# A change to a kernel

A Trainium2 kernel in Tile. Each change is traced through the code before it is run; then its result is given, and at the end why.

## The reference

~~~python
import math
import jax, jax.numpy as jnp
from jax import lax
import numpy as np
D_MODEL = 1024
BATCH = 1
SEQ = 2048
DEPTH = 1
DEC_BATCH = 8
DEC_SEQ = 1
PAST_LEN = 16384
PAGE_SIZE = 128
MIX_W = D_MODEL
GROUP_W = MIX_W // 2
RET_HEADS = 4
RET_DK = GROUP_W // RET_HEADS
RET_DV = GROUP_W // RET_HEADS
HG_HEADS = 4
HG_DK = GROUP_W // HG_HEADS
HG_DV = GROUP_W // HG_HEADS
N_IN_COLS = 8 * GROUP_W
CHUNK = 64
ROPE_BASE = 10000.0
NORM_EPS = 1e-6
kernel_name = "retention_hgrn2_parallel_heads_step"
def rmsnorm(x, g):
    xf = x.astype(jnp.float32)
    y = xf * lax.rsqrt(jnp.mean(xf * xf, axis=-1, keepdims=True) + NORM_EPS)
    return (y * g.astype(jnp.float32)).astype(x.dtype)
def head_rmsnorm(o, g):
    B, L, H, dv = o.shape
    y = o * lax.rsqrt(jnp.mean(o * o, axis=-1, keepdims=True) + NORM_EPS)
    return y.reshape(B, L, H * dv) * g.astype(jnp.float32)
def rotary(x, pos):
    half = x.shape[-1] // 2
    freqs = 1.0 / (ROPE_BASE ** (jnp.arange(half, dtype=jnp.float32) / half))
    ang = pos[:, None] * freqs[None, :]
    c = jnp.cos(ang)[None, :, None, :]
    s = jnp.sin(ang)[None, :, None, :]
    x1, x2 = x[..., :half], x[..., half:]
    return jnp.concatenate([x1 * c - x2 * s, x1 * s + x2 * c], axis=-1)
def chunked_decay_recurrence(q, k, v, logf, s0):
    B, L, H, DK = q.shape
    DV = v.shape[-1]
    C = math.gcd(L, CHUNK)
    n = L // C
    def to_chunks(a):
        return a.astype(jnp.float32).reshape(B, n, C, H, a.shape[-1]).transpose(1, 0, 3, 2, 4)
    qs, ks, vs, gs = to_chunks(q), to_chunks(k), to_chunks(v), to_chunks(logf)
    mask = jnp.tril(jnp.ones((C, C), dtype=bool))[:, :, None]
    scalar_decay = logf.shape[-1] == 1
    def step(S, inp):
        qc, kc, vc, gc = inp
        b = jnp.cumsum(gc, axis=2)
        o_inter = jnp.einsum('bhtd,bhdv->bhtv', qc * jnp.exp(b), S)
        diff = b[:, :, :, None, :] - b[:, :, None, :, :]
        decay = jnp.exp(jnp.where(mask, diff, -jnp.inf))
        if scalar_decay:
            A = jnp.einsum('bhtd,bhsd->bhts', qc, kc) * decay[..., 0]
        else:
            A = jnp.einsum('bhtd,bhsd,bhtsd->bhts', qc, kc, decay)
        o = o_inter + jnp.einsum('bhts,bhsv->bhtv', A, vc)
        bC = b[:, :, -1:, :]
        S_new = jnp.exp(bC[:, :, 0, :])[..., None] * S + jnp.einsum(
            'bhsd,bhsv->bhdv', kc * jnp.exp(bC - b), vc)
        return S_new, o
    S, o = lax.scan(step, s0.astype(jnp.float32), (qs, ks, vs, gs))
    o = o.transpose(1, 0, 3, 2, 4).reshape(B, L, H, DV)
    return o, S
def mixer_layer(x, pos, s_ret, s_hg, norm_g, w_in, ret_g, hg_g, lb, w_out):
    B, L, _ = x.shape
    h = rmsnorm(x, norm_g)
    p = (h @ w_in).astype(jnp.float32)
    rq, rk, rv, rg, hq, hf, hi, hgate = jnp.split(p, 8, axis=-1)
    rq = rotary(rq.reshape(B, L, RET_HEADS, RET_DK), pos)
    rk = rotary(rk.reshape(B, L, RET_HEADS, RET_DK), pos) * (RET_DK ** -0.5)
    rv = rv.reshape(B, L, RET_HEADS, RET_DV)
    log_gamma = jnp.log1p(-jnp.exp2(-5.0 - jnp.arange(RET_HEADS, dtype=jnp.float32)))
    log_gamma = jnp.broadcast_to(log_gamma[None, None, :, None], (B, L, RET_HEADS, 1))
    o_ret, s_ret_new = chunked_decay_recurrence(rq, rk, rv, log_gamma, s_ret)
    o_ret = head_rmsnorm(o_ret, ret_g) * jax.nn.silu(rg)
    lbf = lb.astype(jnp.float32)
    logf = jnp.logaddexp(jnp.log(lbf), jnp.log1p(-lbf) + jax.nn.log_sigmoid(hf))
    kin = (1.0 - lbf) * jax.nn.sigmoid(-hf)
    hq_act = jax.nn.silu(hq)
    o_hg, s_hg_new = chunked_decay_recurrence(
        hq_act.reshape(B, L, HG_HEADS, HG_DK), kin.reshape(B, L, HG_HEADS, HG_DK),
        hi.reshape(B, L, HG_HEADS, HG_DV), logf.reshape(B, L, HG_HEADS, HG_DK), s_hg)
    o_hg = head_rmsnorm(o_hg, hg_g) * jax.nn.silu(hgate)
    o_cat = jnp.concatenate([o_ret, o_hg], axis=-1).astype(x.dtype)
    y = x + o_cat @ w_out
    return y, s_ret_new.astype(s_ret.dtype), s_hg_new.astype(s_hg.dtype)
def setup_inputs(seed: int = 0) -> dict:
    key = jax.random.key(seed)
    ks = jax.random.split(key, 12)
    f32 = jnp.float32
    return {
        "x_prompt": jax.random.normal(ks[0], (BATCH, SEQ, D_MODEL), f32),
        "x_sample": jax.random.normal(ks[1], (DEC_BATCH, DEC_SEQ, D_MODEL), f32),
        "state_ret": 0.3 * jax.random.normal(ks[2], (DEPTH, DEC_BATCH, RET_HEADS, RET_DK, RET_DV), f32),
        "state_hgrn": 0.3 * jax.random.normal(ks[3], (DEPTH, DEC_BATCH, HG_HEADS, HG_DK, HG_DV), f32),
        "norm_g": 1.0 + 0.01 * jax.random.normal(ks[4], (DEPTH, D_MODEL), f32),
        "w_in": jax.random.normal(ks[5], (DEPTH, D_MODEL, N_IN_COLS), f32) * D_MODEL ** -0.5,
        "ret_norm_g": 1.0 + 0.01 * jax.random.normal(ks[6], (DEPTH, GROUP_W), f32),
        "hg_norm_g": 1.0 + 0.01 * jax.random.normal(ks[7], (DEPTH, GROUP_W), f32),
        "hg_lb": 0.5 * jax.random.normal(ks[8], (DEPTH + 1, GROUP_W), f32),
        "w_out": jax.random.normal(ks[9], (DEPTH, 2 * GROUP_W, D_MODEL), f32) * (2 * GROUP_W) ** -0.5 * 0.5,
        "final_norm_g": 1.0 + 0.01 * jax.random.normal(ks[10], (D_MODEL,), f32),
    }
def reference(x_prompt, x_sample, state_ret, state_hgrn, norm_g, w_in, ret_norm_g, hg_norm_g,
              hg_lb, w_out, final_norm_g):
    Bp, Lp, _ = x_prompt.shape
    Bs, Ls, _ = x_sample.shape
    pos_prompt = jnp.arange(Lp, dtype=jnp.float32)
    pos_sample = PAST_LEN + jnp.arange(Ls, dtype=jnp.float32)
    lb_all = jnp.cumsum(jax.nn.softmax(hg_lb.astype(jnp.float32), axis=0), axis=0)
    hp, hs = x_prompt, x_sample
    rp_list, hp_list, rs_list, hs_list = [], [], [], []
    for l in range(DEPTH):
        zero_ret = jnp.zeros((Bp, RET_HEADS, RET_DK, RET_DV), state_ret.dtype)
        zero_hg = jnp.zeros((Bp, HG_HEADS, HG_DK, HG_DV), state_hgrn.dtype)
        hp, r_p, g_p = mixer_layer(hp, pos_prompt, zero_ret, zero_hg, norm_g[l], w_in[l],
                                   ret_norm_g[l], hg_norm_g[l], lb_all[l], w_out[l])
        hs, r_s, g_s = mixer_layer(hs, pos_sample, state_ret[l], state_hgrn[l], norm_g[l], w_in[l],
                                   ret_norm_g[l], hg_norm_g[l], lb_all[l], w_out[l])
        rp_list.append(r_p); hp_list.append(g_p); rs_list.append(r_s); hs_list.append(g_s)
    y_prompt = rmsnorm(hp, final_norm_g)
    y_sample = rmsnorm(hs, final_norm_g)
    new_ret_prompt = jnp.stack(rp_list, axis=0)
    new_hgrn_prompt = jnp.stack(hp_list, axis=0)
    new_ret_sample = jnp.stack(rs_list, axis=0)
    new_hgrn_sample = jnp.stack(hs_list, axis=0)
    return (y_prompt, y_sample, new_ret_prompt, new_hgrn_prompt, new_ret_sample, new_hgrn_sample)
_drawn_inputs = setup_inputs
def setup_inputs(seed=0):
    import zlib
    import numpy as np
    out = dict(_drawn_inputs(seed))
    spreads = {}
    factors = {'norm_g': 11.37, 'ret_norm_g': 63.413, 'hg_norm_g': 62.221, 'final_norm_g': 33.311}
    for name, (base, spread) in spreads.items():
        noise = np.random.default_rng([zlib.crc32(name.encode()), seed]).standard_normal(out[name].shape)
        drawn = base * np.exp(spread * noise) if base else spread * noise
        out[name] = __import__('jax').numpy.asarray(drawn.astype(out[name].dtype))
    for name, factor in factors.items():
        out[name] = (out[name] * factor).astype(out[name].dtype)
    return out
~~~

## The kernel

This version passes the check below. Parts that the changes do not touch are left out, as marked.

~~~python
from contextlib import ExitStack
import numpy as np
import concourse.bass as bass
import concourse.tile as tile
from concourse import mybir
from concourse._compat import with_exitstack
from concourse.masks import make_identity
F32 = mybir.dt.float32
F32R = mybir.dt.float32r
U8 = mybir.dt.uint8
AF = mybir.ActivationFunctionType
ALU = mybir.AluOpType
PSUM = bass.MemoryType.PSUM
DRAM = bass.MemoryType.DRAM
P = 128
D = 1024
KT = D // P
T = 2048
HALF = T // 2
NB = 8
NH = 4
CH = HALF // P
GW = 512
EPS = 1e-6
KSCALE = P ** -0.5
GAMMA = [1.0 - 2.0 ** (-5 - h) for h in range(NH)]
# ... lines 27 to 34 left out
def step_kernel(ctx, tc, a, out):
    nc = tc.nc
    pe, act, dve, pool, sp = nc.tensor, nc.scalar, nc.vector, nc.gpsimd, nc.sync
    const = ctx.enter_context(tc.tile_pool(name="const", bufs=1))
    sm = ctx.enter_context(tc.tile_pool(name="sm", bufs=2))
    xp = ctx.enter_context(tc.tile_pool(name="xp", bufs=1))
    wp = ctx.enter_context(tc.tile_pool(name="wp", bufs=3))
    rawp = ctx.enter_context(tc.tile_pool(name="rawp", bufs=6))
    ps_pj = ctx.enter_context(tc.tile_pool(name="ps_pj", bufs=2, space=PSUM))
    ps_lv = ctx.enter_context(tc.tile_pool(name="ps_lv", bufs=2, space=PSUM))
    ps_o = ctx.enter_context(tc.tile_pool(name="ps_o", bufs=2, space=PSUM))
    ps_tr = ctx.enter_context(tc.tile_pool(name="ps_tr", bufs=2, space=PSUM))
    dr = ctx.enter_context(tc.tile_pool(name="dr", bufs=1, space=DRAM))
    o_dram = dr.tile([8, P, T], F32, tag="o_dram", name="o_dram")
    d_dram = dr.tile([8, NB, P], F32, tag="d_dram", name="d_dram")
    vd_dram = dr.tile([2, NB, GW], F32, tag="vd_dram", name="vd_dram")
    vg_dram = [
        [[dr.tile([CH, P, GW], F32, tag=f"{x}{n}{ty}", name=f"{x}{n}{ty}") for ty in range(2)] for n in range(2)]
        for x in ("v_dram", "qg_dram", "kg_dram")
    ]
    qt_dram = dr.tile([2 * CH, P, GW], F32, tag="qt_dram", name="qt_dram")
    dg_dram = dr.tile([8, NB, P], F32, tag="dg_dram", name="dg_dram")
    a_dram = [dr.tile([P, KT, 2 * P], F32, tag=f"a_dram{p}", name=f"a_dram{p}") for p in range(8)]
    s_dram = [dr.tile([2, P, 2, 4, P], F32, tag=f"s_dram{p}", name=f"s_dram{p}") for p in range(8)]
    w_sums_dram = [
        {op: dr.tile([P, 4, GW], F32, tag=f"ws{n}{op}", name=f"ws{n}{op}") for op in ("T1", "T2", "T3", "T4")}
# ... lines 61 to 76 left out
    sp.dma_start(g_in, a["norm_g"])
# ... lines 78 to 84 left out
    lbd = const.tile([P, NH], F32, name="lbd")
    lb = const.tile([P, NH], F32, name="lb")
    lb1 = const.tile([P, NH], F32, name="lb1")
# ... lines 88 to 92 left out
    def rsqrt_mean(dst, src, n, eps):
        pool.tensor_scalar(dst, src, 1.0 / n, eps, op0=ALU.mult, op1=ALU.add)
        pool.tensor_tensor(dst, dst, mhalf[: dst.shape[0], : dst.shape[1]], op=ALU.pow)
    def hi_lo(h, l, src):
        act.activation(h, src, AF.Copy)
        dve.tensor_tensor(l, src, h.bitcast(F32), op=ALU.subtract)
    def split(r, name):
        h = wp.tile([P, D], F32R, tag="wh", name=name + "h")
        l = wp.tile([P, D], F32R, tag="wl", name=name + "l")
        hi_lo(h, l, r)
        return h, l
    def behind(f):
        last = {}
        for i in reversed(nc.cur_bb.bb.instructions):
            if i.engine in (dve.engine, act.engine, sp.engine) and i.engine not in last:
                last[i.engine] = i
                if len(last) == 3:
                    break
        with ExitStack() as es:
            for i in last.values():
                es.enter_context(tc.issue_after(i))
# ... lines 114 to 133 stand in the diff
    def x_alloc(blk):
        pl = x0p[0] if blk % 2 else xp
        x_cur[blk] = tuple(pl.tile([P, KT, 528], F32R, tag=f"x{t}{1 - blk % 2}", name=f"x{t}{blk}") for t in "hl")
    def x_load(blk, kp):
        r = rawp.tile([P, 2, 512], F32, tag="raw", name=f"xr{blk}{kp}")
        for j in range(2):
            sp.dma_start(
                r[:, :, j * 256 : j * 256 + 256], a_dram[2 * blk + j][:, 2 * kp : 2 * kp + 2]
            )
        return r
    def x_split(blk, kp, r):
        xh, xl = x_cur[blk]
        kk = slice(2 * kp, 2 * kp + 2)
        hi_lo(xh[:, kk, :512], xl[:, kk, :512], r)
    V_ORDER = [4, 5, 6, 7, 2, 3, 0, 1]
    TOK = V_ORDER + [1, 2, 4, 5, 3, 6, 7, 0] + list(range(8))
# ... lines 150 to 155 stand in the diff
    a21 = [[abp.tile([P, 4, P], F32R, tag=f"z{t}{n}", name=f"a21{t}{n}") for t in "hl"] for n in range(2)]
    side = [xp.tile([P, KT, 528], F32R, tag=f"x{t}1", name=f"wv_{t}") for t in "hl"]
    Bop = {}
    for n, op in enumerate(("B21", "B11")):
        Bop[op] = [
            t.rearrange("p k n -> p (k n)")[:, n * 2048 : n * 2048 + 2048].rearrange("p (k n) -> p k n", k=4)
# ... lines 162 to 168 stand in the diff
            return [t[k // 2][:, k % 2] for t in b12]
        return [t[:, k] for t in Bop[op]]
    bank_n = [0]
    def bank(shape, name, at=None):
        if at is not None:
            return ((ps_pj, ps_lv)[at]).tile(shape, F32, tag=("pj", "lv")[at], name=name)
        pl, tag = ((ps_pj, "pj"), (ps_lv, "lv"), (ps_o, "o"), (ps_tr, "tr"))[(0, 1, 2, 0, 1, 2, 3)[bank_n[0] % 7]]
        bank_n[0] += 1
        return pl.tile(shape, F32, tag=tag, name=name)
    xr = {}
    def tok_load(i):
        p = TOK[i]
        xr[i] = [rawp.tile([P, 4, 2 * P], F32, tag="raw", name=f"xr{i}{j}") for j in range(2)]
        for j, r in enumerate(xr[i]):
            src = a_dram[p] if spooled(i) else a["x_t"][p]
            sp.dma_start(r, src[:, 4 * j : 4 * j + 4])
        if spooled(i):
            sraw[i] = [rawp.tile([P, 2, 4, P], F32, tag="raw", name=f"S{n}_{i}") for n in range(2)]
            for n, r in enumerate(sraw[i]):
                sp.dma_start(r, s_dram[p][n])
# ... lines 189 to 194 left out
    def stats(i):
        p = V_ORDER[i]
        ms = sm.tile([P, 4], F32, tag="ms", name=f"ms{p}")
        for j in range(2):
            c = 2 * p + j
            for h in range(2):
                r = vq.tile([P, GW], F32, tag="xn", name=f"xn{c}{h}", bufs=2)
                sp.dma_start(r, a["x_prompt"][0, c * P : (c + 1) * P, h * GW : (h + 1) * GW])
                act.activation(r, r, AF.Square, accum_out=ms[:, 2 * h + j : 2 * h + j + 1])
        pool.tensor_tensor(ms[:, 0:2], ms[:, 0:2], ms[:, 2:4], op=ALU.add)
        rsqrt_mean(rs_all[:, 2 * p : 2 * p + 2], ms[:, 0:2], D, EPS)
    spread_to = {}
    dgs = {}
    def spread_dg(i):
        t = vq.tile([P, GW], F32, tag="rk", name=f"dg{i}")
        dgs[i] = [t[:, :P], t[:, P : 2 * P]]
        for dg, c in zip(dgs[i], (2 * TOK[i], 2 * TOK[i] + 1)):
            dve.tensor_scalar(dg, ident, rs_all[:, c : c + 1], None, op0=ALU.mult)
    def spread(i):
# ... lines 214 to 216 left out
        dst = vq.tile([P, GW], F32, tag="rq", name=f"rb{i}")[:, :256]
        act.activation(dst, pt.rearrange("p a b -> p (a b)"), AF.Copy)
        spread_to[i] = dst
    sop = {}
    def tok_ops(i):
        r0, r1 = xr[i]
        for j, r in enumerate((r0, r1)):
            if not spooled(i):
                for k in range(4):
                    kk = 4 * j + k
                    dve.scalar_tensor_tensor(
                        r[:, k], r[:, k], g_in[:, kk : kk + 1], spread_to[i], op0=ALU.mult, op1=ALU.mult
# ... lines 229 to 233 left out
            if not spooled(i):
                sp.dma_start(a_dram[TOK[i]][:, kk], r)
# ... lines 236 to 238 left out
        ta, tb = (rawp.tile([P, 2, 4, P], F32, tag="raw", name=f"S{n}_{i}") for n in range(2))
        s2, s3, s1, s4 = ta[:, 0], ta[:, 1], tb[:, 0], tb[:, 1]
        dve.tensor_tensor(s1, a21, a22, op=ALU.add)
# ... lines 242 to 245 left out
        for n, t in enumerate(sraw[i]):
            sp.dma_start(s_dram[TOK[i]][n], t)
    sraw = {}
    def s_split(i, m):
        hl = split(sraw[i][m].rearrange("p s k t -> p (s k t)"), f"s{i}{m}")
        for n, op in enumerate((("S2", "S3"), ("S1", "S4"))[m]):
            sop[i, op] = [
                x[:, n * 512 : n * 512 + 512].rearrange("p (k t) -> p k t", k=4) for x in hl
# ... lines 254 to 260 left out
    def v_out(n, c, ty, src):
        half, cc = divmod(c, CH)
        sp.dma_start(vg_dram[n][half][ty][cc], src)
# ... lines 264 to 271 left out
    def turn(dst, src, cs, name):
        x = src.rearrange("p (h two d) -> p h two d", two=2, d=64)
        y = dst.rearrange("p (h two d) -> p h two d", two=2, d=64)
        t1, t2 = (vq.tile([P, GW], F32, tag="xn", name=f"t{n}{name}", bufs=2) for n in range(2))
# ... lines 276 to 281 left out
        dve.tensor_tensor(
            t1[:np_].rearrange("p (h d) -> p h d", d=64), src.rearrange("p (h d) -> p h d", d=64), c, op=ALU.mult
        )
        dve.tensor_tensor(u[:np_, :, 1], x[:, :, 0], sn, op=ALU.mult)
        dve.scalar_tensor_tensor(u[:np_, :, 0], x[:, :, 1], -1.0, sn, op0=ALU.mult, op1=ALU.mult)
        dve.tensor_tensor(dst, t1[:np_], t2[:np_], op=ALU.add)
    def rot_load(i):
        rot[i] = vq.tile([P, 2, P], F32, tag="rot", name=f"rot{i}")
        sp.dma_start(rot[i], a["rot"][TOK[i]])
    rot = {}
    def v_pair(i, after):
        n_set = i // N_V
        ca = 2 * TOK[i]
        box, banks = {}, {}
        def keep(tag, ps):
            box[tag] = vq.tile([P, GW], F32, tag="u2" if tag == "u2" else "s1", name=f"{tag}_{i}")
            act.activation(box[tag], ps, AF.Copy)
        def emit(c, ty, ps, plus):
            key = n_set == 2 and ty == 0
            if key:
                pl, tag = (abp, "zh0") if c % 2 else (vq, "rk")
                o = pl.tile([P, GW], F32, tag=tag, name=f"rk{c}")
                rk[c] = o
            else:
                o = vq.tile([P, GW], F32, tag="vo", name=f"vo{i}{c}{ty}", bufs=3)
            src = o if plus else ps
            if plus == "p5":
                act.activation(o, ps, AF.Copy)
                dve.tensor_tensor(o, o, box[plus], op=ALU.add)
            elif plus:
                dve.tensor_tensor(o, ps, box[plus], op=ALU.add)
            elif not n_set:
                act.activation(o, ps, AF.Copy)
            if n_set and ty:
                sg = box[plus] if plus else o
# ... lines 317 to 320 left out
            if n_set == 1 and ty == 0:
                q_wait.append((c, o))
# ... lines 323 to 351 left out
    def q_flip():
        c, o = q_wait.pop()
# ... lines 354 to 413 left out
    def wg_decode_out(n):
# ... lines 415 to 419 left out
        sg = vq.tile([NB, GW], F32, tag="rg", name=f"gds{n}")
        act.activation(sg, u, AF.Sigmoid)
        dve.tensor_tensor(u, u, sg, op=ALU.mult)
# ... lines 423 to 436 left out
    def wg_fetch(m, op):
        wg_raw[op] = []
        g_sums = w_sums_dram[m]
        if op not in g_sums:
            k0, c0 = 4 * (int(op[1]) - 1), GW * (int(op[2]) - 1)
# ... lines 442 to 493 left out
    def plain_out(i, c, ty, ps):
        cc = 2 * V_ORDER[i] + c
        o = vq.tile([P, GW], F32, tag="vo", name=f"vp{cc}{ty}", bufs=3)
        act.activation(o, ps, AF.Copy, scale=rs_all[:, cc : cc + 1])
# ... lines 498 to 516 left out
    sp.dma_start(pk, a["pack"])
    dve.tensor_tensor(xs, xs, g_in.unsqueeze(2).to_broadcast([P, KT, NB]), op=ALU.mult)
# ... lines 519 to 566 left out
    act.activation(lb, lbd, AF.Sigmoid)
    act.activation(lb1, lbd, AF.Sigmoid, scale=-1.0)
# ... lines 569 to 575 left out
    heads = [slice(h * P, (h + 1) * P) for h in range(NH)]
    def r_load(c, x):
        rb_of[c, x] = vq.tile([P, GW], F32, tag="r" + x, name=f"r{x}{c}")
        src = qt_dram[c] if x == "q" else vg_dram["vg".index(x)][c // CH]["vg".index(x)][c % CH]
        sp.dma_start(rb_of[c, x], src)
    def r_flip(c):
        pt = ps_tr.tile([P, 4, P], F32, tag="tr", name=f"pkt{c}")
        for h, cc in enumerate(heads):
            pe.transpose(pt[:, h], rk[c][:, cc], ident)
        act.activation(zz["kT"], pt.rearrange("p a b -> p (a b)"), AF.Copy)
        for h, cc in enumerate(heads):
            act.activation(rk[c][:, cc], rk[c][:, cc], AF.Copy, scale=gkd[:, h : h + 1])
    def r_score(c):
        pa = ps_o.tile([P, 4, P], F32, tag="o", name=f"par{c}")
        for h, cc in enumerate(heads):
            pe.matmul(pa[:, h], zz["kT"][:, cc], rb_of[c, "q"][:, cc], start=True, stop=True)
        for h, cc in enumerate(heads):
            dve.scalar_tensor_tensor(zz["rA"][:, cc], pa[:, h], gk[:, h : h + 1], causal, op0=ALU.mult, op1=ALU.mult)
    def r_update(c):
        pu = ps_o.tile([P, 4, P], F32, tag="o", name=f"pur{c}")
        for h, cc in enumerate(heads):
            pe.matmul(pu[:, h], rk[c][:, cc], rb_of[c, "v"][:, cc], start=True, stop=True)
        rb_of[c, "u"] = pu
    def r_out(c):
        po = ps_o.tile([P, 4, P], F32, tag="o", name=f"por{c}")
        for h, cc in enumerate(heads):
            pe.matmul(po[:, h], zz["rA"][:, cc], rb_of[c, "v"][:, cc], start=True, stop=c == 0)
            if c:
                pe.matmul(po[:, h], rb_of[c, "q"][:, cc], zz["rS"][:, cc], start=False, stop=True)
        pu = rb_of[c, "u"]
        for h, cc in enumerate(heads):
            if c:
                dve.scalar_tensor_tensor(zz["rS"][:, cc], zz["rS"][:, cc], GAMMA[h] ** P, pu[:, h], op0=ALU.mult, op1=ALU.add)
            else:
                dve.tensor_copy(zz["rS"][:, cc], pu[:, h])
        o = vq.tile([P, GW], F32, tag="vo", name=f"obr{c}", bufs=3)
        ms = sm.tile([P, 4], F32, tag="oms", name=f"omr{c}")
        for h, cc in enumerate(heads):
            act.activation(o[:, cc], po[:, h], AF.Square, scale=P ** -0.5, accum_out=ms[:, h : h + 1])
        pool.tensor_tensor(ms, ms, epsg, op=ALU.add)
        pool.tensor_tensor(ms, ms, mhalf[:, :4], op=ALU.pow)
        for h, cc in enumerate(heads):
            dve.scalar_tensor_tensor(
                o[:, cc], po[:, h], ms[:, h : h + 1], rb_of[c, "g"][:, cc], op0=ALU.mult, op1=ALU.mult
            )
        rb_of[c, "o"] = o
    def r_turn(c):
        o = rb_of[c, "o"]
        pt = ps_tr.tile([P, 4, P], F32, tag="tr", name=f"potr{c}")
        for h, cc in enumerate(heads):
            pe.transpose(pt[:, h], o[:, cc], ident)
        for h, cc in enumerate(heads):
            act.activation(o[:, cc], pt[:, h], AF.Copy, scale=ng[:, h : h + 1])
        pool.dma_start(
            o_dram[:NH, :, c * P : (c + 1) * P].rearrange("h d t -> d h t"), o.rearrange("p (h t) -> p h t", t=P)
        )
    def r_last():
        sf = vq.tile([P, GW], F32, tag="vo", name="sf", bufs=3)
        for h, cc in enumerate(heads):
            dve.tensor_scalar(sf[:, cc], zz["rS"][:, cc], 1.0 / GAMMA[h], None, op0=ALU.mult)
        pool.dma_start(
            out["new_ret_prompt"][0, 0].rearrange("h d v -> d h v"), sf.rearrange("p (h v) -> p h v", v=P)
        )
    def r_steps(p):
        ca, cb = 2 * p, 2 * p - 1
        cb = min(cb, 2 * N_V - 1)
        at = {}
        def put(n, *f):
# ... lines 644 to 659 stand in the diff
        return at
    n_tok = len(TOK)
    SPLIT_AT = 3
    for i in range(2, n_tok):
        after = {n: [] for n in range(7)}
        m, j = i // N_V + 1, i % N_V
        if N_V <= i < 2 * N_V:
            after[2.5] = [q_flip]
        if N_V < i <= 2 * N_V:
            after.setdefault(0.5 if i < 2 * N_V else 2, []).append(q_flip)
        if i in (N_V, 2 * N_V):
# ... lines 671 to 700 left out
        if m < 3:
# ... lines 702 to 704 left out
            if j == 7:
                after[0] += [lambda m=m: wg_decode_out(m)]
                for n, (_, op, _) in enumerate(CHAIN):
                    after[n] = [lambda m=m, op=op: wg_fetch(m, op)] + after[n]
        if i >= N_V - 1 and j in (7, 0) and i < n_tok - 1:
            for n, (_, op, _) in enumerate(CHAIN):
                if (n + SPLIT_AT) // 7 == (j + 1) % N_V:
                    after[(n + SPLIT_AT) % 7] += [lambda op=op: behind(lambda: wg_split(op))]
        if i == n_tok - 1:
            after[0] += [w_load]
            after[1] += [lambda: x_alloc(0), lambda: x_raw.update({(0, kp): x_load(0, kp) for kp in range(4)})]
            for kp in range(4):
                after[3 + kp] += [lambda kp=kp: behind(lambda: x_split(0, kp, x_raw[0, kp]))]
            after[4] += [w_load]
        v_pair(i, after)
    ectx = ExitStack()
    rctx = ExitStack()
    pools = {}
# ... lines 723 to 730 stand in the diff
        pools["S"] = [up.tile([P, P], F32, tag=f"S{u}", name=f"S{u}") for u in range(NH)]
    SEGS = {
        0: [(0, 512, 0, 0), (512, 256, 1, 0), (768, 264, 1, 256)],
        1: [(0, 512, 2, 0), (512, 512, 3, 0)],
    }
    def seg_steps(w, half, seg, name, evac):
        t0, n, blk, b0 = seg
        box = {}
        def step(part):
            if part == 0:
                box["ps"] = ps_pj.tile([P, n], F32, tag="pj", name=f"pj{name}_{t0}")
# ... lines 742 to 753 left out
    def w_load_ahead():
        while len(w_ready) < min(w_used[0] + AHEAD, len(want)):
            w_load()
    def sub_steps(half, j, name, evac, seg_list=None):
        box = []
        def w():
            if not box:
                box.append(w_next(j))
            return box[0]
        return [seg_steps(w, half, seg, name, evac) for seg in SEGS[half]]
    def values(n, half, ty, h, g):
        v = pools["vp"].tile([P, 4, P], F32, tag="v", name=f"v{n}{half}{ty}{h}{g}")
        sp.dma_start(v, vg_dram[n][half][ty][4 * g : 4 * g + 4, :, h * P : (h + 1) * P].rearrange("c t d -> t c d"))
        return v
    def hgrn_proj(half, h):
        name = f"h{half}{h}"
        u = {}
        def alloc():
            if not u:
                for x, n, b in (("f", HALF + NB, 1), ("k", HALF + NB, 2), ("q", HALF + NB, 1), ("qt", HALF, 2)):
                    u[x] = pools["ep"].tile([P, n], F32, tag=f"u{x}", name=f"{x}{name}", bufs=b)
            return u
        def evac_f(t0, n, ps):
            f, k = alloc()["f"], u["k"]
            tt = slice(t0, t0 + n)
            xr = pools["tp"].tile([P, 512], F32, tag="tmp", name=f"fx{name}{t0}")
# ... lines 780 to 789 stand in the diff
            sg = pools["tp"].tile([P, 512], F32, tag="tmp", name=f"qs{name}{t0}")
            act.activation(sg[:, :n], ps, AF.Sigmoid)
            dve.tensor_tensor(q[:, tt], ps, sg[:, :n], op=ALU.mult)
            m = min(t0 + n, HALF)
            dve.tensor_tensor(qt[:, t0:m], q[:, t0:m], f[:, t0:m], op=ALU.mult)
        steps = [
            sub_steps(half, HF * NH + h, "f" + name, evac_f),
            sub_steps(half, HQ * NH + h, "q" + name, evac_q),
        ]
        return u, steps
    def tail_steps(half, hd, acol, qcol, vcol, kT, decay, old, eps, gcol, name, ksb, ns):
        st = pools["up"].tile([P, ns, P], F32, tag=f"st{ns}", name=f"st{name}")
        ob = {}
        def kt(g):
# ... lines 804 to 807 left out
            ksb[g] = pools["tp"].tile([P, 4, P], F32, tag="ks", name=f"ks{name}{g}", bufs=2)
            act.activation(ksb[g], pt, AF.Copy)
        def uu(g):
# ... lines 811 to 813 left out
            for j in range(4):
                c = 4 * g + j
                dst = st[:, c % ns] if c < CH - 1 else pools["S"][hd - NH]
                src = old if c == 0 else st[:, (c - 1) % ns]
                if src is None:
                    dve.tensor_copy(dst, pu[:, j])
                else:
                    dve.scalar_tensor_tensor(dst, src, decay(c), pu[:, j], op0=ALU.mult, op1=ALU.add)
        def oo(g):
# ... lines 823 to 830 left out
            for j in range(4):
                jk = pools["tp"].tile([P, P], F32, tag="jk", name=f"jk{name}{g}{j}", bufs=1)
# ... lines 833 to 835 left out
            ob[g] = pools["tp"].tile([P, 4, P], F32, tag="ob", name=f"ob{name}{g}", bufs=2)
            for j in range(4):
                dve.scalar_tensor_tensor(
                    ob[g][:, j], po[:, j], rs[:, j : j + 1], gcol(4 * g + j), op0=ALU.mult, op1=ALU.mult
                )
        def tr(g):
# ... lines 842 to 844 left out
            ot = pools["tp"].tile([P, 512], F32, tag="ot", name=f"ot{name}{g}", bufs=2)
            act.activation(ot, pt.rearrange("p a b -> p (a b)"), AF.Copy, scale=ng[:, hd : hd + 1])
# ... lines 847 to 849 left out
        return dict(k0=lambda: kt(0), k1=lambda: kt(1), u0=lambda: uu(0), u1=lambda: uu(1),
                    o0=lambda: oo(0), o1=lambda: oo(1), t0=lambda: tr(0), t1=lambda: tr(1))
    def joined(*fs):
        def run():
            for f in fs:
                f()
        return run
    def keep_state(half, hd, name):
# ... lines 858 to 860 left out
        dve.tensor_copy(old, pools["S"][hd - NH])
        return old
    def hgrn_rec(half, h, u):
        name = f"h{half}{h}"
        hd = NH + h
        f, k, q, qt = u["f"], u["k"], u["q"], u["qt"]
        A = pools["A"]
        box = {}
        vcol, gcol = (lambda c, n=n: box[n, c // 4][:, c % 4] for n in "vg")
        def load():
# ... lines 871 to 882 left out
        def products():
            box["fp"] = pools["ep"].tile([P, HALF], F32, tag="fp", name=f"fp{name}")
            for li in range(len(LEVELS)):
                two = spans(li).rearrange("p (n two) -> p n two", two=2)
                dve.tensor_tensor(spans(li + 1), two[:, :, 0], two[:, :, 1], op=ALU.mult)
        def update(li):
# ... lines 889 to 892 left out
            dve.tensor_tensor(
                kv[:, :, 0, :], kv[:, :, 0, :], two[:, :, 1:2].to_broadcast([P, nb, b]), op=ALU.mult
            )
            dve.tensor_tensor(
                qv[:, :, 1, :], qv[:, :, 1, :], two[:, :, 0:1].to_broadcast([P, nb, b]), op=ALU.mult
            )
        def keep(li):
            b = LEVELS[li]
            ss = pools["ep"].tile([P, 3 * 512], F32, tag="kept", name=f"kept{name}{li}")
            act.activation(ss[:, 512:], k[:, :HALF], AF.Copy)
            act.activation(
                ss[:, :512].rearrange("p (n b) -> p n b", b=b), views(b)[0][:, :, 1, :], AF.Copy
# ... lines 905 to 907 left out
        def small(dst, li, ss=None):
            b = LEVELS[li]
            m = 32 // (2 * b)
            for c in range(CH):
                for i in range(4):
# ... lines 913 to 920 left out
                    pe.matmul(dst[32 * i : 32 * i + 32, c], kk, qq, start=True, stop=True)
        def put(src, li):
            b = LEVELS[li]
            m = 32 // (2 * b)
            mk = lmask[:, li * 16 : (li + 1) * 16].rearrange("p (n b) -> p n b", b=b)
            dve.copy_predicated(
                box["Ab"].rearrange("p c (n two b) -> p c n two b", two=2, b=b)[:, :, :, 1, :],
                mk.unsqueeze(1).to_broadcast([P, CH, m, b]),
                src.rearrange("p c (n b) -> p c n b", b=b),
            )
        def scores0():
            box["Ab"] = pools["up"].tile([P, CH, 32], F32, tag="Ab", name=f"Ab{name}")
# ... lines 933 to 941 left out
            dve.tensor_tensor(
                box["Ab"], pd, id32.unsqueeze(1).to_broadcast([P, CH, 32]), op=ALU.mult
            )
            put(p0, 0)
            keep(1)
        def scores(li):
            pl = ps_lv.tile([P, 2, CH, 16], F32, tag="lv", name=f"pl{name}{li}")
            small(pl[:, 0], li, box["kept"])
            small(pl[:, 1], li + 1)
            update(li + 1)
            put(pl[:, 0], li)
            put(pl[:, 1], li + 1)
            keep(li + 2)
        def scores3():
# ... lines 956 to 971 left out
            for i in (0, 64):
                act.activation(A[i : i + 32, :, i + 32 : i + 64], p5[i : i + 32], AF.Copy)
            act.activation(A[0:64, :, 64:128], p6, AF.Copy)
            for i in range(4):
                pp = slice(32 * i, 32 * i + 32)
                act.activation(A[pp, :, pp], box["Ab"][pp], AF.Copy)
        old = keep_state(half, hd, name)
        t = tail_steps(
            half, hd, lambda c: A[:, c], lambda c: qt[:, c * P : (c + 1) * P], vcol, k,
            lambda c: spans(7)[:, c : c + 1], old, EPS, gcol, name, {}, CH,
        )
# ... lines 983 to 990 stand in the diff
        return steps
    def collect(h, u):
        for dst, key in ((dq, "q"), (dk, "k"), (df, "f")):
            dve.tensor_copy(dst[:, NH + h], u[key][:, HALF:])
    t_dram = {
        (x, n): dr.tile([P, 2, 4, GW], F32, tag=f"t{x}{n}", name=f"t_dram{x}{n}") for x in "hl" for n in range(2)
    }
    traw = {}
    def t_load_raw(k):
        traw[k] = [rawp.tile([P, 2, GW], F32, tag="raw", name=f"wot{k}{n}") for n in range(3)]
        for n in range(2):
            sp.dma_start(
# ... lines 1003 to 1014 left out
    def t_spool(k, n):
        ra, rb, t = traw[k]
        for x, y in zip("hl", split((t, ra)[n].rearrange("p a b -> p (a b)"), f"wos{k}{n}")):
            pool.dma_start(t_dram[x, n][:, :, k], y.bitcast(F32).rearrange("p (a b) -> p a b", a=2))
    dec = {}
    def d_load(hd):
        ty, h = divmod(hd, NH)
        S = rawp.tile([P, NB, P], F32, tag="raw", name=f"dS{hd}")
        vb = rawp.tile([P, NB, P], F32, tag="raw", name=f"dv{hd}")
        sp.dma_start(S, (a["state_ret"], a["state_hgrn"])[ty][0, :, h].rearrange("b d v -> d b v"))
        sp.dma_start(vb, vd_dram[ty, :, h * P : (h + 1) * P].partition_broadcast(P))
        dec["l", hd] = (S, vb)
    def d_mul(hd, n):
        ty, h = divmod(hd, NH)
        S, vb = dec["l", hd]
        if n == 0:
            kd = dk[:, hd].unsqueeze(2).to_broadcast([P, NB, P])
            dve.tensor_tensor(vb, vb, kd, op=ALU.mult)
        elif ty == 1:
            fd = df[:, hd].unsqueeze(2).to_broadcast([P, NB, P])
            dve.tensor_tensor(S, S, fd, op=ALU.mult)
    def d_add(hd):
        ty, h = divmod(hd, NH)
        S, vb = dec["l", hd]
        if ty == 0:
            dve.scalar_tensor_tensor(S, S, GAMMA[h], vb, op0=ALU.mult, op1=ALU.add)
        else:
            dve.tensor_tensor(S, S, vb, op=ALU.add)
        if hd == 0:
            dec["q"] = pools["up"].tile([P, 8, 32], F32, tag="dqp", name="dqp")
            dve.tensor_copy(dec["q"][:, :, 8:32], zero.unsqueeze(1).to_broadcast([P, 8, 24]))
            dve.tensor_copy(dec["q"][:, :, 0:8], dq)
    def d_mm(hd):
        S, vb = dec["l", hd]
        ty, h = divmod(hd, NH)
        sp.dma_start(out[("new_ret_sample", "new_hgrn_sample")[ty]][0, :, h].rearrange("b d v -> d b v"), S)
        e = pools["tp"].tile([P, 512], F32, tag="tmp", name=f"de{hd}")
        pt = ps_o.tile([P, 256], F32, tag="o", name=f"pd{hd}")
        four(pt, dec["q"][:, hd], S.rearrange("p b d -> p (b d)"), True, True)
        act.activation(e[:, :256], pt, AF.Copy)
# ... lines 1055 to 1069 left out
    def d_rs():
        dve.scalar_tensor_tensor(dec["o"], dec["o"], dec["ms"], dec["g"], op0=ALU.mult, op1=ALU.mult)
    def d_tr():
        pt = ps_tr.tile([P, 8 * NB], F32, tag="tr", name="pdt")
        pe.transpose(pt, dec["o"], ident[: 8 * NB, : 8 * NB])
        dve.tensor_tensor(
            dq, pt.rearrange("p (u b) -> p u b", b=NB), ng.unsqueeze(2).to_broadcast([P, 8, NB]), op=ALU.mult
        )
    wd = {}
    def wd_load(k):
        wd[k] = rawp.tile([P, D], F32, tag="raw", name=f"wd{k}")
        before = next(i for i in reversed(nc.cur_bb.bb.instructions) if i.engine == sp.engine)
        with tc.issue_after(before):
            sp.dma_start(wd[k], a["w_out"][k * P : (k + 1) * P, :])
# ... lines 1084 to 1087 left out
    def wd_out():
        y, ms = dec["y"], sm.tile([P, 2], F32, tag="yms", name="ymsd")[:NB]
        for i in range(2):
            cc = slice(i * GW, i * GW + GW)
            t = pools["tp"].tile([P, GW], F32, tag="tmp", name=f"yd{i}")[:NB]
            for n in range(2):
                j = 2 * i + n
                act.activation(t[:, n * 256 : n * 256 + 256], wd["ps"][32 * j : 32 * j + NB], AF.Copy)
            dve.tensor_tensor(y[:NB, cc], y[:NB, cc], t, op=ALU.add)
            act.activation(t, y[:NB, cc], AF.Square, accum_out=ms[:, i : i + 1])
        pool.tensor_tensor(ms[:, 0:1], ms[:, 0:1], ms[:, 1:2], op=ALU.add)
        rsqrt_mean(ms[:, 0:1], ms[:, 0:1], D, EPS)
        dve.scalar_tensor_tensor(y[:NB], y[:NB], ms[:, 0:1], fg[:NB], op0=ALU.mult, op1=ALU.mult)
        pool.dma_start(out["y_sample"], y[:NB])
    side_at = []
    for hd, at in enumerate((4.22, 5.01, 5.24, 6.01, 6.16, 6.31, 7.01, 7.22)):
        steps = [d_load, lambda hd: d_mul(hd, 0), lambda hd: d_mul(hd, 1), d_add, d_mm]
        for f, d in zip(steps, (0, 0.06, 0.085, 0.11, 0.25)):
            side_at.append((at + d, lambda f=f, hd=hd: f(hd)))
    for k, at in enumerate((0.5, 1.1, 2.1, 3.1)):
        steps = [t_load_raw] + [lambda k, n=n: t_sum(k, n) for n in range(4)]
        steps += [lambda k, n=n: t_spool(k, n) for n in range(2)]
        for f, d in zip(steps, (0, 0.1, 0.115, 0.13, 0.145, 0.17, 0.22)):
            side_at.append((at + d, lambda f=f, k=k: f(k)))
# ... lines 1112 to 1114 left out
    def place(steps, extra):
        out_, extra = [], list(extra)
        for n, s in enumerate(steps):
            while extra and extra[0][0] <= n / len(steps):
                out_.append((0, extra.pop(0)[1]))
            out_.append(s)
        return out_ + [(0, s) for _, s in extra]
    def merge(fill, rec, span=0.98):
        total, due = sum(w for w, _ in fill), sum(w for w, _ in rec)
        at, n, need = 0.0, 0, 0.0
        for w, s in fill:
            while n < len(rec) and (need + rec[n][0]) * span * total <= at * due:
# ... lines 1127 to 1131 left out
        for _, s in rec[n:]:
            s()
    def weave(steps, extra, lo=0.0, hi=1.0):
        out_, n = [], 0
        for i, s in enumerate(steps):
            while n < len(extra) and lo + (hi - lo) * n / len(extra) <= i / len(steps):
                out_.append((0, extra[n]))
                n += 1
            out_.append(s)
        return out_ + [(0, e) for e in extra[n:]]
    def unit(i):
        half, h = order[i]
        u, subs = hgrn_proj(half, h)
        steps = []
        if i in SEG_MAJOR:
            for n in range(len(SEGS[half])):
# ... lines 1148 to 1152 left out
                steps += group
        else:
            for sub in subs:
                for g in sub:
                    steps += g
        return steps, u
    SEG_MAJOR = (0, 3, 4, 7)
    def x_steps(blk):
# ... lines 1161 to 1163 left out
        def load(kp):
            raw[kp] = x_load(blk, kp)
        def part(kp):
            behind(lambda: x_split(blk, kp, raw[kp]))
            if kp + 1 < 4:
                load(kp + 1)
        return [lambda: (x_alloc(blk), load(0))] + [lambda kp=kp: part(kp) for kp in range(4)]
    wo = []
    def wo_steps(i):
        def alloc():
            pl = x0p[0] if i else xp
            wo.append(tuple(pl.tile([P, 4, D], F32R, tag=f"x{t}{1 - i}", name=f"wo{t}{i}") for t in "hl"))
        def part(j):
            oh, ol = wo[i]
            k = 4 * i + j
            r = rawp.tile([P, D], F32, tag="raw", name=f"wor{k}")
            sp.dma_start(r, a["w_out"][k * P : (k + 1) * P, :])
            act.activation(oh[:, j], r, AF.Copy)
# ... lines 1182 to 1191 left out
    rec = []
    tail = r_steps(N_V)
    tail_f = [lambda n=n: [f() for f in tail[n]] for n in sorted(tail)]
    for i in range(len(order)):
        fill, u = unit(i)
        fill = place(fill, [(at, lambda f=f: behind(f)) for at, f in side_steps(i)])
        if i == 0:
            head = [n for n, (w, f) in enumerate(fill) if w][:8]
            early = [fill[n][1] for n in head]
            fill = [x for n, x in enumerate(fill) if n not in head]
            x_raw.update({(1, kp): x_load(1, kp) for kp in range(4)})
            for n, f in enumerate(early):
                f()
                if n in (0, 2, 4, 6, 7):
                    tail_f.pop(0)()
            r_last()
            actx.close()
            x0p.append(ctx.enter_context(tc.tile_pool(name="x0p", bufs=1, side="right")))
            x_alloc(1)
            scan_pools()
        merge(fill, rec)
        rec = hgrn_rec(*order[i], u)
    fg = pools["tp"].tile([P, D], F32, tag="fg", name="fg", bufs=1)
    sp.dma_start(fg, a["final_norm_g"].partition_broadcast(P))
    Top = {}
    t1, t2 = [], []
    def topv(op, k):
# ... lines 1219 to 1221 left out
    def t_load(n, pair):
        for x, t in zip("hl", Top[n]):
            pool.dma_start(t, t_dram[x, pair[0]][:, pair[1]])
    def t2_load():
        for x in "hl":
            t2.append([pools["vp"].tile([P, GW], F32R, tag="v", name=f"oT2{x}{n}") for n in range(4)])
            for n in range(4):
                pool.dma_start(t2[-1][n], t_dram[x, 0][:, 0, n])
    def y_load(x_src, n, name):
        y = rawp.tile([P, D], F32, tag="raw", name=f"y{name}")
        sp.dma_start(y[:n], x_src)
        return y
    def finish_y(ps, y, dst, n, name, junk):
        ms = sm.tile([P, 2], F32, tag="yms", name=f"yms{name}")
        for i in range(2):
            cc = slice(i * 512, (i + 1) * 512)
            dve.tensor_tensor(y[:n, cc], ps[i][:n], y[:n, cc], op=ALU.add)
            act.activation(junk()[:n], y[:n, cc], AF.Square, accum_out=ms[:n, i : i + 1])
        pool.tensor_tensor(ms[:n, 0:1], ms[:n, 0:1], ms[:n, 1:2], op=ALU.add)
        rsqrt_mean(ms[:n, 0:1], ms[:n, 0:1], D, EPS)
        dve.scalar_tensor_tensor(y[:n], y[:n], ms[:n, 0:1], fg[:n], op0=ALU.mult, op1=ALU.mult)
        pool.dma_start(dst, y[:n])
    junks = [0]
    def junk():
        junks[0] += 1
        return pools["tp"].tile([P, 512], F32, tag="tmp", name=f"yj{junks[0]}")
    oc = {}
    def o_load(c):
        r = rawp.tile([P, 8, P], F32, tag="raw", name=f"or{c}")
        sp.dma_start(r, o_dram[:, :, c * P : (c + 1) * P].rearrange("h p t -> p h t"))
        oc[c] = split(r.rearrange("p h t -> p (h t)"), f"oc{c}_")
# ... lines 1253 to 1284 left out
    def op_load(i):
        oraw[i] = [rawp.tile([P, 8, P], F32, tag="raw", name=f"or{c}") for c in (2 * i, 2 * i + 1)]
        for c, r in zip((2 * i, 2 * i + 1), oraw[i]):
            sp.dma_start(r, o_dram[:, :, c * P : (c + 1) * P].rearrange("h p t -> p h t"))
# ... lines 1289 to 1291 left out
    def queued(f, engines):
        with ExitStack() as es:
            for e in engines:
                before = next(i for i in reversed(nc.cur_bb.bb.instructions) if i.engine == e.engine)
                es.enter_context(tc.issue_after(before))
            f()
    def op_s12(i):
        a11, a12, a21, a22 = op_views(i)
        ta, tb = (rawp.tile([P, 2, 4, P], F32, tag="raw", name=f"oS{n}_{i}") for n in range(2))
        osum[i] = (ta, tb)
        dve.tensor_tensor(tb[:, 0], a21, a22, op=ALU.add)
# ... lines 1303 to 1308 left out
    def op_pair(i, src, n0, n1, pl=None):
# ... lines 1310 to 1312 left out
        else:
            h, l = (pl.tile([P, D], F32R, tag="q" + t, name=f"op{i}{n0}{t}", bufs=2) for t in "hl")
# ... lines 1315 to 1323 left out
    def op_a22(i):
        h, l = (pools["tp"].tile([P, GW], F32R, tag=t, name=f"op{i}A22{t}", bufs=2) for t in ("ks", "ob"))
# ... lines 1326 to 1328 left out
    def xr_load(i):
        for c in (2 * i, 2 * i + 1):
            xro[c] = op.tile([P, D], F32, tag="xro", name=f"xro{c}", bufs=3)
            sp.dma_start(xro[c], a["x_prompt"][0, c * P : (c + 1) * P, :])
    def y_sq(c, col, ms):
        jk = pools["tp"].tile([P, GW], F32, tag="tmp", name=f"yj{c}{col}")
        act.activation(jk, xro[c][:, col], AF.Square, accum_out=ms)
    def y_out(c, ms, last):
        rows = slice(c * P, (c + 1) * P)
        pool.tensor_tensor(ms[:, 0:1], ms[:, 0:1], ms[:, 1:2], op=ALU.add)
        rsqrt_mean(ms[:, 0:1], ms[:, 0:1], D, EPS)
        cols = [slice(0, 512), slice(512, D)] if last else [slice(0, D)]
        for n, cc in enumerate(cols):
            dve.scalar_tensor_tensor(
                xro[c][:, cc], xro[c][:, cc], ms[:, 0:1], fg[:, cc], op0=ALU.mult, op1=ALU.mult
            )
            ((sp, act)[n] if last else pool).dma_start(out["y_prompt"][0, rows, cc], xro[c][:, cc])
    def o_pair(i, after):
        ca, cb = 2 * i, 2 * i + 1
        last = cb == T // P - 1
        box = {}
        lo, hi = slice(0, GW), slice(GW, D)
        ms = {c: sm.tile([P, 2], F32, tag="yms", name=f"yms{c}") for c in (ca, cb)}
        def keep(key):
            box[key] = pools["tp"].tile([P, GW], F32, tag="tmp", name=f"o{key}_{i}")
# ... lines 1354 to 1415 left out
    for x in "hl":
        t1.append([
            pools["vp"].tile([P, GW], F32R, tag="v", name=f"oT1{x}{n}") if x == "h"
# ... lines 1419 to 1439 left out
        after = {}
# ... lines 1441 to 1530 left out
~~~

## The check

Each version is built for the chip and then run in the instruction-level simulator with its race detector on. The run must end, and the outputs must be finite and agree with the reference within bounds. A version can fail by a data race, a semaphore race, a deadlock, NaN or inf, wrong values, a read of memory that it has not written, or a refusal by the build. The simulator fills memory that was never written with NaN and refuses most reads of bytes that still belong to an earlier tile. Tile gives a tile its slot at its first write; tiles of one tag take their slots in the order in which the code first writes them, while other ready work may be reordered; a deadlock over slots is found when the kernel is built.

## Change 1, to the kernel above

~~~diff
--- before.py
+++ after.py
@@ -114,20 +114,32 @@
             f()
     order = [(half, h) for half in range(2) for h in range(NH)]
     want = [g * NH + h for half, h in order for g in (HF, HQ)]
-    w_ready = []
+    w_ready, w_stores = [], []
+    w_kept = [dr.tile([2 * NH, P, D], F32, tag=f"w_kept{t}", name=f"w_kept{t}") for t in "hl"]
     w_used = [0]
     def w_load():
         if len(w_ready) < len(want):
             n, j = len(w_ready), want[len(w_ready)]
+            if n >= 2 * NH:
+                hl = tuple(wp.tile([P, D], F32R, tag="w" + t, name=f"w{n}_{t}") for t in "hl")
+                for t, x in zip(hl, w_kept):
+                    sp.dma_start(t.bitcast(F32), x[n - 2 * NH])
+                w_ready.append(hl)
+                return
             r = rawp.tile([P, D], F32, tag="raw", name=f"wr{n}")
             sp.dma_start(r, a["w_in"][j])
             w_ready.append(split(r, f"w{n}_"))
+            for t, x in zip(w_ready[-1], w_kept):
+                w_stores.append((x[n], t))
     def w_next(j):
         n = w_used[0]
         assert want[n] == j
         while len(w_ready) <= n:
             w_load()
         w_used[0] += 1
+        while w_stores:
+            dst, t = w_stores.pop(0)
+            pool.dma_start(dst, t.bitcast(F32))
         return w_ready[n]
     x_cur = {}
     x0p = []
@@ -150,6 +162,7 @@
     N_V = len(V_ORDER)
     vctx = ExitStack()
     vq = vctx.enter_context(tc.tile_pool(name="vq", bufs=1))
+    vt = vctx.enter_context(tc.tile_pool(name="vt", bufs=1))
     actx = ExitStack()
     abp = actx.enter_context(tc.tile_pool(name="abp", bufs=1, side="right"))
     ablk = [abp.tile([P, 6, 4, P], F32R, tag=f"ab{t}", name=f"ab_{t}") for t in "hl"]
@@ -162,7 +175,7 @@
             for t in side
         ]
     for op in ("T2", "T3", "T1", "B22", "T4"):
-        Bop[op] = [vq.tile([P, 4, GW], F32R, tag=op + t, name=op + t) for t in "hl"]
+        Bop[op] = [vt.tile([P, 4, GW], F32R, tag=op + t, name=op + t) for t in "hl"]
     b12 = [[wp.tile([P, 2, GW], F32R, tag="w" + t, name=f"B12{t}{n}") for n in range(2)] for t in "hl"]
     def wv(op, k):
         if op == "B12":
@@ -644,16 +657,15 @@
             at.setdefault(n, []).extend(f)
         if p:
             put(0, lambda: r_load(cb, "g"))
-            put(0.5, lambda: r_flip(cb))
-            put(1.5, lambda: r_score(cb), lambda: r_update(cb))
-            put(2.5, lambda: r_out(cb))
-            put(4.5, lambda: r_turn(cb))
+            put(1, lambda: r_flip(cb))
+            put(2, lambda: r_score(cb), lambda: r_update(cb))
+            put(3, lambda: r_out(cb))
+            put(5, lambda: r_turn(cb))
         if p:
             put(0.5, lambda: r_turn(ca - 2))
         if p < N_V:
-            late = 0 if p else 0.5
-            put(2.5, lambda: r_load(ca, "q"), lambda: r_load(ca, "v"))
-            put(3 + late, lambda: r_flip(ca))
+            put(3, lambda: r_load(ca, "q"), lambda: r_load(ca, "v"))
+            put(3.5, lambda: r_flip(ca))
             put(4, lambda: r_load(ca, "g"))
             put(4.5, lambda: r_score(ca), lambda: r_update(ca))
             put(5.5, lambda: r_out(ca), lambda: r_load(ca + 1, "q"), lambda: r_load(ca + 1, "v"))
@@ -723,8 +735,8 @@
     def scan_pools():
         vctx.close()
         pools["ep"] = ectx.enter_context(tc.tile_pool(name="ep", bufs=1, side="right"))
+        pools["vp"] = ctx.enter_context(tc.tile_pool(name="vp", bufs=12))
         pools["tp"] = ctx.enter_context(tc.tile_pool(name="tp", bufs=4))
-        pools["vp"] = ctx.enter_context(tc.tile_pool(name="vp", bufs=12))
         up = pools["up"] = rctx.enter_context(tc.tile_pool(name="up", bufs=1))
         pools["A"] = up.tile([P, CH, P], F32, tag="Ah", name="Ah")
         dve.memset(pools["A"], 0.0)
@@ -780,10 +792,8 @@
             sg = pools["tp"].tile([P, 512], F32, tag="tmp", name=f"fs{name}{t0}")
             act.activation(sg[:, :n], ps, AF.Sigmoid)
             act.activation(xr[:, :n], ps, AF.Sigmoid, scale=-1.0)
-            dve.tensor_scalar(
-                f[:, tt], sg[:, :n], lb1[:, h : h + 1], lb[:, h : h + 1], op0=ALU.mult, op1=ALU.add
-            )
-            dve.tensor_scalar(k[:, tt], xr[:, :n], lb1[:, h : h + 1], None, op0=ALU.mult)
+            act.activation(f[:, tt], sg[:, :n], AF.Identity, scale=lb1[:, h : h + 1], bias=lb[:, h : h + 1])
+            act.activation(k[:, tt], xr[:, :n], AF.Copy, scale=lb1[:, h : h + 1])
         def evac_q(t0, n, ps):
             f, q, qt = (alloc()[x] for x in ("f", "q", "qt"))
             tt = slice(t0, t0 + n)
@@ -983,8 +993,8 @@
         def last():
             if half == 1:
                 pool.dma_start(out["new_hgrn_prompt"][0, 0, h], pools["S"][hd - NH])
-        steps = [(0, scores0), (2.3, lambda: scores(1)), (0, load), (2.3, lambda: scores(3)), (2.3, scores3)]
-        steps += [(1.9, t["k0"]), (0.9, joined(t["u0"], t["k1"])), (1.1, t["u1"]),
+        steps = [(1.0, scores0), (2.3, lambda: scores(1)), (0, load), (2.3, lambda: scores(3)), (2.3, scores3)]
+        steps += [(1.9, t["k0"]), (0.3, t["k1"]), (0.9, t["u0"]), (0.8, t["u1"]),
                   (1.2, t["o0"]), (0.6, t["o1"]), (1.4, t["t0"]), (0.6, t["t1"]), (0, last)]
         if half == 0:
             steps.insert(0, (0, lambda: collect(h, u)))
~~~

### Trace

**Step 1. Hunks in the diff's order.**
- `w_load`/`w_next`: new DRAM tiles `w_kept` (h, l), each `[8, 128, 1024]` F32. Loads 0..7 queue stores, and loads 8..15 read them back into `wh`/`wl`.
- `vt`: a new SBUF pool in `vctx`, above `vq`.
- The `Bop` tiles T2, T3, T1, B22, T4 move from `vq` to `vt`.
- `r_steps`: keys change. The r_flip, r_score/r_update, r_out and r_turn calls on `cb` go from 0.5/1.5/2.5/4.5 to 1/2/3/5. The loads of q and v for `ca` move to 3 and its flip to 3.5.
- `scan_pools`: `vp` opens before `tp`.
- `evac_f`: two VectorE `tensor_scalar` become ScalarE activations with scale and bias.
- `hgrn_rec`: weights change, and the joined step `u0`+`k1` is split with `k1` first.

**Step 2. Does `w_kept` return the right matrices?** `order` has four heads in half 0, then the same four in half 1. `want` therefore has 16 entries with `want[n] == want[n - 8]`. Load 8 reads `x[0]`, load 12 reads `x[4]` and load 15 reads `x[7]`. The stores are `w_stores.append((x[n], t))` for n = 0..7, and `w_next` emits them. Loads 0 and 1 come from the last token pair, and the first `w_next` stores both. Load 7's store is out by the eighth `w_next` at the latest, which calls `w_load` itself if load 7 is still missing. Load 15 reads `x[7]` much later. The Pool-queue store and the SP-queue load touch the same DRAM tile, so the dependency tracking puts a completion wait between them. The indices and the data close.

**Step 3. Can a `wh`/`wl` slot be reused before its store is emitted?** There are three slots per tag. `w_load_ahead` runs while `len(w_ready) < w_used + AHEAD`. The value of `AHEAD` is in a left-out part. With 2 or 3, load n+3 requires `w_used >= n+1`, and `w_next` for n has then emitted store n. For those values it closes.

**Step 4. Is the DMA legal?** The Trainium skill ties casting DMAs to GpSimd and says that a float32r destination always casts. Here `t.bitcast(F32)` makes both sides float32, so SP may issue the load without a cast. The bytes are those already rounded by `hi_lo`. Whether the builder demands that a float32r matmul operand have a writer of that dtype is something the Trainium skill does not say. This stays open and carries no verdict.

**Step 5. Pools.** `vt` opens after `vq` in the same `vctx`, and `vctx.close()` closes it first, in stack order. The sum of the tiles is unchanged. `vp` and `tp` swap places within `ctx`, and their sizes do not change. The `Bop` lists are still found under the same names. No space growth appears.

**Step 6. `evac_f`.** The old line computed `sg*lb1 + lb`. The new one is `Identity(scale*sg + bias)` with the `[P,1]` operands `lb1` and `lb`, which is the same value. `k` is `xr*lb1` through Copy with a scale. `lb` and `lb1` are written by `act.activation(lb, lbd, AF.Sigmoid)` and the next line. The operands are in SBUF and are legal for ScalarE.

**Step 7. `hgrn_rec`.** The old joined step ran `u0`, then `k1`. Now `k1` runs first. `kt(1)` fills `ksb[1]` from the `ks` tag, whose `bufs=2` lets `ksb[0]` and `ksb[1]` live together. `uu(0)` then follows with `ksb[0]` still held. That closes.

**Step 8. `r_steps` for a middle pair, p = 3.** Here ca = 6 and cb = 5. The sequence is:
- 0: load g for 5.
- 0.5: r_turn(4).
- 1: r_flip(5).
- 2: r_score(5), r_update(5).
- 3: r_out(5), then loads q and v for 6.
- 3.5: r_flip(6).
- 4: load g for 6.
- 4.5: r_score(6), r_update(6).
- 5: r_turn(5).
- 5.5: r_out(6), then loads q and v for 7.

At key 3 `put` appends r_out(5) before the loads, so the single `rq` and `rv` slots are read before they are refilled. `zz["kT"]` is read at 2 and overwritten at 3.5. `zz["rA"]` is read at 3 and overwritten at 4.5. The order within a pair holds. Where `v_pair` emits the next odd `rk` into `zh0` relative to key 2 is in left-out lines.

**Step 9. The last trip, p = N_V = 8.** `tail = r_steps(N_V)` gives ca = 16 and cb = min(15, 15) = 15. The branch `p < N_V` is not taken. How many keys result, and who consumes them?
- Before: 0 (load g), 0.5 (r_flip(15), r_turn(14)), 1.5, 2.5 and 4.5 (r_turn(15)). That is five keys, because flip and turn shared 0.5.
- After: 0 (load g), 0.5 (r_turn(14) alone), 1 (r_flip(15)), 2 (r_score, r_update), 3 (r_out(15)) and 5 (r_turn(15)). That is six keys.

`tail_f` is built with one entry per key in `sorted(tail)`. Its consumer is unchanged: `if n in (0, 2, 4, 6, 7): tail_f.pop(0)()`, over the eight entries of `early`. That makes five pops:
- n = 0 runs key 0.
- n = 2 runs key 0.5.
- n = 4 runs key 1.
- n = 6 runs key 2.
- n = 7 runs key 3.

Key 5 remains in `tail_f`. The printed code goes straight on to `r_last()`, `actx.close()` and `scan_pools()`, and no printed line calls the remaining entry. r_turn(15) is never emitted. No assertion on `tail_f` is printed.

**Step 10. What r_turn(15) would have written.** Its `pool.dma_start(o_dram[:NH, :, c * P : (c + 1) * P]...)` is the printed write of the retention heads' outputs. With c = 15 it fills `o_dram[0:4, :, 1920:2048]`. The HGRN tails belong to heads from `NH` up, so they do not cover these rows. `rS` is still right, since `r_out(15)` ran before `r_last`, so the returned retention state is unaffected.

The reader is `op_load(7)`: `sp.dma_start(r, o_dram[:, :, c * P : (c + 1) * P]...)` for c = 14 and 15. `o_load(15)` has the same form. At c = 15 the load takes heads 0..3 from DRAM bytes that nothing wrote. There is no producer for a dependency to wait on. The simulator's fill there is NaN, and it would go through the operand sums into the last 128 rows of `y_prompt`.

**Step 11. Weighing.** The missing r_turn(15) is certain on every schedule, because it follows from a count of six entries against five pops. The float32r operand loaded through a bitcast and the hidden `zh0` timing are only possibilities. The first event expected is the load of chunk 15 from never-written `o_dram` bytes. NaN in `y_prompt` is its consequence and the nearest alternative label. The forecast is a failure by a read of unwritten memory.

Verdict before the run: it reads memory that it has not written, or goes out of bounds (chance of passing: 4 in 100).

### Result

The version produced NaN or inf.

~~~text
NonfiniteError: o_dram_86 has 65536 nan elements, 50%
~~~

## Trying a fix

Steps 9 and 10 found it. The 65536 NaNs are 4 heads × 128 × 128; 50% matches half of an eight-head `o_dram` load of one chunk, 15. The split of key 0.5 set it off. A sixth pop must precede `r_last()`, keeping the new keys.

~~~diff
--- before.py
+++ after.py
@@ -1213,5 +1213,5 @@
             for n, f in enumerate(early):
                 f()
-                if n in (0, 2, 4, 6, 7):
+                if n in (0, 1, 2, 4, 6, 7):
                     tail_f.pop(0)()
             r_last()
~~~

Six pops now consume keys 0, 0.5, 1, 2, 3 and 5, so `r_turn(15)` writes its part of `o_dram` before `vq` closes. Flip, score, output and turn of chunk 15 stand again at positions 2, 4, 6 and 7; only `r_turn(14)` comes one position earlier, with its output already made. No tile or byte is added. The remaining risk is a fault in the reload from `w_kept` or in the moved keys that the NaN hid. A pass is likely. Chance of passing: 90 in 100.

The patched version passed the check.

The run confirms that six pops cure the fault under this check; the patched version was not run on a chip. The patch gives up no part of the change. "must precede `r_last()`" is too strict: a sixth pop between `r_last()` and `vctx.close()` in `scan_pools()` would also do, and so would `r_turn(14)` sharing key 1 at the last trip. "No tile or byte is added" is false: the sixth call creates the PSUM tile `potr15`, as before the change.

## Why change 1 failed

The case is decided by a rule that the code sets: every entry of `tail_f` has to be popped, since no printed line drains or asserts the remainder. The tuple in `if n in (0, 2, 4, 6, 7):` is older than the change; there `r_flip(cb)` and `r_turn(ca - 2)` shared key 0.5, so its five pops were enough. A chip would be harmed too (not run): the program lacks the write, so the output would use whatever DRAM held.

The trace in hindsight. The forecast was right on the cause, decided by steps 9 and 10. The report is of NaN found in `o_dram` itself, so step 11's "NaN in `y_prompt`" was not the reported site. Step 11's forecast label, a read of unwritten memory, was also not the one reported: the result is NaN or inf. Step 10's "last 128 rows" rests on left-out lines: `op_load` takes chunks 14 and 15 together and the `op_` sums may mix their blocks, so the extent is unsettled. Its claim that the HGRN tails cover only heads from `NH` up also rested on unseen lines; the 50% agrees with it. Step 3's `AHEAD`, step 4's bitcast load and step 8's `zh0` timing were open doubts. The patched version keeps all three and passes, so none of them fails this check; a chip is not settled by that.

To carry over. When a change regroups steps under dictionary keys and another loop pops one entry per key at fixed places, recount keys against pops for the last, truncated trip, and look for a line that drains or asserts the remainder.
